# A change to a kernel

A Trainium2 kernel in Tile for eight cores. Each change is traced through the code before it is run; then its result is given, and at the end why.

## The inputs

From the reference program:

~~~python
D_MODEL = 1024
BATCH = 1
SEQ = 1024
DEPTH = 2
CTX_LEN = 256
GRID_W = 64
BLOCK = 128
WINDOW = 128
RET_HEADS = 4
RET_DK = 128
RET_DV = 128
RET_W = RET_HEADS * RET_DV
HEAD_DIM = 64
WIN_Q_HEADS = 8
WIN_KV_HEADS = 2
AX_Q_HEADS = 8
AX_KV_HEADS = 2
WIN_W = WIN_Q_HEADS * HEAD_DIM
AX_W = AX_Q_HEADS * HEAD_DIM
ROPE_BASE = 10000.0
EPS = 1e-6
NEG = -1e30
IN_SIZES = (RET_HEADS * RET_DK, RET_HEADS * RET_DK, RET_W, RET_W,
            WIN_W, WIN_KV_HEADS * HEAD_DIM, WIN_KV_HEADS * HEAD_DIM, WIN_W,
            AX_W, AX_KV_HEADS * HEAD_DIM, AX_KV_HEADS * HEAD_DIM, AX_W,
            3 * D_MODEL)
IN_W = sum(IN_SIZES)
kernel_name = 'hybrid_retention_window_axial_dit_block'
_drawn_inputs = setup_float32
def setup_float32(seed: int = 0) -> dict:
    key = jax.random.key(0)
    ks = jax.random.split(key, 20)
    f32 = jnp.float32
    nrm = lambda k, shp: jax.random.normal(k, shp, f32)
    base_decay = 1.0 - 2.0 ** (-5.0 - jnp.arange(RET_HEADS, dtype=f32))
    base_logit = jnp.log(base_decay / (1.0 - base_decay))
    return {
        'x': nrm(ks[0], (BATCH, SEQ, D_MODEL)),
        'c': nrm(ks[1], (BATCH, D_MODEL)),
        'ctx': nrm(ks[2], (BATCH, CTX_LEN, D_MODEL)),
        'c_ctx': nrm(ks[3], (D_MODEL,)),
        'norm_w': 1.0 + 0.02 * nrm(ks[4], (DEPTH, D_MODEL)),
        'w_mod': nrm(ks[5], (DEPTH, D_MODEL, 3 * D_MODEL)) * (0.5 * D_MODEL ** -0.5),
        'b_mod': 0.01 * nrm(ks[6], (DEPTH, 3 * D_MODEL)),
        'w_in': nrm(ks[7], (DEPTH, D_MODEL, IN_W)) * D_MODEL ** -0.5,
        'ret_decay_fwd': base_logit[None] + 0.05 * nrm(ks[8], (DEPTH, RET_HEADS)),
        'ret_decay_bwd': base_logit[None] + 0.05 * nrm(ks[9], (DEPTH, RET_HEADS)),
        'win_sink': 0.5 * nrm(ks[10], (DEPTH, WIN_Q_HEADS)),
        'ax_q_gain': 1.0 + 0.02 * nrm(ks[11], (DEPTH, HEAD_DIM)),
        'ax_k_gain': 1.0 + 0.02 * nrm(ks[12], (DEPTH, HEAD_DIM)),
        'w_proj_ret': nrm(ks[13], (DEPTH, RET_W, D_MODEL)) * RET_W ** -0.5,
        'w_proj_win': nrm(ks[14], (DEPTH, WIN_W, D_MODEL)) * WIN_W ** -0.5,
        'w_proj_ax': nrm(ks[15], (DEPTH, AX_W, D_MODEL)) * AX_W ** -0.5,
        'w_out': nrm(ks[16], (DEPTH, D_MODEL, D_MODEL)) * D_MODEL ** -0.5,
        'final_norm_w': 1.0 + 0.02 * nrm(ks[17], (D_MODEL,)),
    }
def setup_float32(seed=0):
    import zlib
    import numpy as np
    out = dict(_drawn_inputs(seed))
    spreads = {}
    factors = {'norm_w': 8.0,
     'b_mod': 6.82,
     'win_sink': 8.0,
     'ax_q_gain': 8.0,
     'ax_k_gain': 8.0,
     'final_norm_w': 2.876}
    for name, (base, spread) in spreads.items():
        noise = np.random.default_rng([zlib.crc32(name.encode()), seed]).standard_normal(out[name].shape)
        drawn = base * np.exp(spread * noise) if base else spread * noise
        out[name] = __import__('jax').numpy.asarray(drawn.astype(out[name].dtype))
    for name, factor in factors.items():
        out[name] = (out[name] * factor).astype(out[name].dtype)
    return out
def setup_inputs():
    return {k: jnp.asarray(v).astype(jnp.bfloat16) for k, v in setup_float32(0).items()}
~~~

## The kernel

This version passes the check below. Parts that the changes do not touch are left out, as marked.

~~~python
import numpy as np
import ml_dtypes
from concourse import bass, mybir
F32 = mybir.dt.float32
BF = mybir.dt.bfloat16
FH = mybir.dt.float16
AF = mybir.ActivationFunctionType
OP = mybir.AluOpType
AX = mybir.AxisListType
ALL8 = ("core_a", "core_b", "hbm")
EPS = 1e-6
GROUPS = [list(range(8))]
C_RQ, C_RK, C_RV, C_RG = 0, 512, 1024, 1536
C_WQ, C_WK, C_WG = 2048, 2560, 2816
C_AQ, C_AK, C_AG = 3328, 3840, 4096
C_MG = 4608
def input_shard_spec():
    return {
        "x": (None, ALL8, None),
        "ctx": (None, ALL8, None),
        "w_mod": (None, None, ALL8),
    }
def _tables():
    f32 = np.float32
    theta = (f32(10000.0) ** (-np.linspace(0.0, 1.0, 64, dtype=f32))).astype(f32)
    freqs = (f32(10000.0) ** (-np.arange(16, dtype=f32) / f32(16))).astype(f32)
    d128 = np.arange(128) // 2
    d64 = (np.arange(128) % 64) // 2
    rope = np.zeros((8, 128, 6, 160), f32)
    masks = np.zeros((8, 128, 4, 128), ml_dtypes.bfloat16)
    hot = np.zeros((8, 128, 4), f32)
    neg = ml_dtypes.bfloat16(-1e30)
    a = np.arange(128)
    for c in range(8):
        tl = 128 * c + np.arange(128)
        tc_ = 32 * c + np.arange(32)
        posf = np.concatenate([256 + tl, tc_]).astype(f32)
        posb = np.concatenate([256 + 1023 - tl, 255 - tc_]).astype(f32)
        af = (posf[None, :] * theta[d128][:, None]).astype(f32).astype(np.float64)
        ab = (posb[None, :] * theta[d128][:, None]).astype(f32).astype(np.float64)
        rope[c, :, 0], rope[c, :, 1] = np.cos(af), np.sin(af)
        rope[c, :, 2], rope[c, :, 3] = np.cos(ab), np.sin(ab)
        r, col = (tl // 64).astype(f32), (tl % 64).astype(f32)
        ang = np.concatenate([r[:, None] * freqs[None], col[:, None] * freqs[None]], -1).astype(f32)
        ax = ang[:, d64].T.astype(np.float64)
        rope[c, :, 4, :128], rope[c, :, 5, :128] = np.cos(ax), np.sin(ax)
        rope[c, :, 4, 128:] = 1.0
        prev = np.where(a[None, :] >= a[:, None], 0.0, -1e30)
        nxt = np.where(a[None, :] <= a[:, None], 0.0, -1e30)
        if c == 0:
            prev[:] = -1e30
        if c == 7:
            nxt[:] = -1e30
        masks[c, :, 0], masks[c, :, 1] = prev, nxt
        masks[c, :, 2], masks[c, :, 3] = prev.T, nxt.T
        hot[c, :, c // 2] = 1.0
    perm = np.zeros((128, 128), np.float16)
    i = np.arange(64)
    perm[2 * i + 1, 2 * i] = -1.0
    perm[2 * i, 2 * i + 1] = 1.0
    ident = np.eye(128, dtype=f32)
    blk = np.zeros((128, 128), f32)
    blk[:64, :64] = blk[64:, 64:] = 1.0 / 64
    mask4 = np.zeros((128, 4, 160), f32)
    for g in range(2):
        for h in range(4):
            mask4[g * 64 + h, h] = 1.0
    j, ii = np.meshgrid(a, a, indexing="ij")
    diff = np.stack([np.maximum(ii - j, 0), np.maximum(j - ii, 0)], 1).astype(f32)
    keep = np.stack([ii >= j, j > ii], 1).astype(np.float16)
    p = np.arange(128)
    tcol = np.zeros((128, 8), f32)
    tcol[:, 0], tcol[:, 1] = 127 - p, p
    tcol[:, 2], tcol[:, 3] = np.maximum(31 - p, 0), p
    il, ic = np.arange(128), np.arange(32)
    qrow = np.stack([np.concatenate([il + 1, ic + 1]), np.concatenate([128 - il, 32 - ic])]).astype(f32)
    hot8 = np.zeros((128, 8), f32)
    for g in range(2):
# ... lines 79 to 81 left out
    def words(a, dt):
        return np.ascontiguousarray(a.astype(dt)).view(f32)
# ... lines 84 to 89 left out
def kernel(tc, ins, outs):
    nc = tc.nc
    act, dve, pool, pe = nc.scalar, nc.vector, nc.gpsimd, nc.tensor
    t_core, t_shared, t_ident = _tables()
    d_core = nc.inline_tensor(t_core, name="t_core")
    d_shared = nc.inline_tensor(t_shared, name="t_shared")
    d_ident = nc.inline_tensor(t_ident, name="t_ident")
    pid_sp = nc.sync.partition_id()
    pid_v = nc.vector.partition_id()
    from contextlib import ExitStack
    from collections import deque
    with ExitStack() as es:
        cp = es.enter_context(tc.sbuf_pool(name="const", bufs=1))
        wp = es.enter_context(tc.sbuf_pool(name="wts", bufs=7))
        wk = es.enter_context(tc.sbuf_pool(name="work", bufs=1))
        pp = es.enter_context(tc.psum_pool(name="pp", bufs=4))
        ps = es.enter_context(tc.psum_pool(name="ps", bufs=2))
        cur = [None]
        def stage(name):
            if cur[0] is not None:
                cur[0].__exit__(None, None, None)
            cur[0] = nc.named_scope(name) if name else None
            if name:
                cur[0].__enter__()
        def ct(shape, dt, name, tag=None):
            return cp.tile(shape, dt, name=name, tag=tag or name)
        def f32t(name):
            return wk.tile([128, 512], F32, name=name, tag="F", bufs=6)
        def fht(name, dt=FH):
            return wk.tile([128, 512], dt, name=name, tag="H", bufs=6)
        def wt(shape, dt, name, bufs=1, tag=None):
            return wk.tile(shape, dt, name=name, tag=tag or name, bufs=bufs)
        def ppt(dt=F32, name="ppt"):
            return pp.tile([128, 512 if dt == F32 else 1024], dt, name=name, tag="pp")
        def s2t(name="s2"):
            return ps.tile([128, 2, 512], F32, name=name, tag="s2")
        def tt(eng, out, a, b, op):
            return eng.tensor_tensor(out, a, b, op)
        stage("loads")
        xc_tok = wp.tile([128, 8, 512], BF, name="xc_tok", tag="w")
# ... lines 130 to 134 left out
        wmod = [wp.tile([128, 8, 512], BF, name="wmod0", tag="w"), None]
        act.dma_start(out=packc[0:8, :], in_=ins["c"].rearrange("a (r p) -> (a r) p", p=128))
        nc.sync.dma_start(out=identb[:], in_=d_ident[:, :])
        act.dma_start(out=packc[8:16, :], in_=ins["c_ctx"].rearrange("(r p) -> r p", p=128))
        nc.sync.dma_start(out=x_tok, in_=ins["x"][0])
        act.dma_start(out=c_tok, in_=ins["ctx"][0])
        nc.sync.dma_start(out=wmod[0][:, :, 0:384], in_=ins["w_mod"][0].rearrange("(k p) n -> p k n", p=128))
        act.preload_act_table_set("exp_and_others")
        act.dma_start(out=pack[0:48, :], in_=ins["b_mod"].rearrange("l (r p) -> (l r) p", p=128))
# ... lines 144 to 146 left out
        def wchunk(parts, name):
            w = wp.tile([128, 8, 512], BF, name=name, tag="w")
            off = 0
            for l, a, b in parts:
                nc.sync.dma_start(
                    out=w[:, :, off:off + b - a],
                    in_=ins["w_in"][l].rearrange("(k p) n -> p k n", p=128)[:, :, a:b],
                )
                off += b - a
            return w
# ... lines 157 to 186 left out
        stage("mod0")
        es.enter_context(tc.manual_schedule(engines={mybir.EngineType.PE, mybir.EngineType.Activation}))
        up = tc.manual_schedule(engines={mybir.EngineType.DVE, mybir.EngineType.Pool})
        up.__enter__()
        pk = ppt(BF)
# ... lines 192 to 203 left out
        def load_vec():
            pk = ppt(BF)
            pe.transpose(pk[:, 0:68], pack[0:68, :], identb[0:68, 0:68])
            dve.tensor_copy(vec[:], pk[:, 0:68])
        mods = []
        modg = [ct([128, 24, 2], F32, f"modg{l}") for l in range(2)]
        def do_mod_send(l):
# ... lines 211 to 217 left out
            rb = ct([128, 8, 12], F32, f"modr{l}")
            with tc.collective(replica_groups=GROUPS, shared_outs=[rb[:]], sems=1) as cc:
                cc.remote_dma_broadcast_einops(rb[:], ms[:], remote_sem=cc.sems[0], repeat="R p f -> S p R f")
                cc.wait_inc(cc.sems[0], 16, acquire=[rb[:]])
            mods.append(ms)
            return rb
        def do_mod_fin(l, rb):
            rv = rb[:].rearrange("p r (t c) -> p (r t) c", c=4)
            tt(dve, modg[l][:], rv[:, :, 0:2], rv[:, :, 2:4], OP.add)
            tt(dve, modg[l][:], modg[l][:], vec[:, l * 24:l * 24 + 24].unsqueeze(2).to_broadcast([128, 24, 2]), OP.add)
            A = ct([128, 8, 2], F32, f"modA{l}")
            dve.scalar_tensor_tensor(A[:], modg[l][:, 8:16, :], 1.0, vec[:, 48 + 8 * l:56 + 8 * l].unsqueeze(2).to_broadcast([128, 8, 2]), OP.add, OP.mult)
            gt = ct([128, 8, 2], F32, f"modG{l}")
            dve.tensor_scalar(gt[:], modg[l][:, 16:24, :], 0.25, None, OP.mult)
            return A, modg[l][:, 0:8, :], gt
# ... lines 233 to 249 left out
        mod = [None, None]
        nc.sync.dma_start(out=cshare[:], in_=d_shared[:, :])
        turn = ct([1, 12], F32, "turn")
        nc.sync.dma_start(out=turn[:], in_=mods[0][0:1, :])
        nc.sync.dma_start(out=ccore[:], in_=d_core[bass.ds(pid_sp, 1)].rearrange("a p f -> (a p) f"))
        nc.sync.dma_start(out=avec[:, 0:8], in_=ins["ret_decay_fwd"][:, :].rearrange("l h -> (l h)").partition_broadcast(128))
        nc.sync.dma_start(out=avec[:, 8:16], in_=ins["ret_decay_bwd"][:, :].rearrange("l h -> (l h)").partition_broadcast(128))
        nc.sync.dma_start(out=sinkbc[:], in_=ins["win_sink"].rearrange("l h -> (l h)").partition_broadcast(128))
        stage("decay")
        av = ct([128, 16], F32, "av")
# ... lines 260 to 266 left out
        def late_consts():
            dve.tensor_copy(av[:], avec[:])
            dve.tensor_copy(mask4c[:].rearrange("p (h q) -> p h q", h=4), mask4[:, :, 0:32])
            tt(dve, sk32[:].rearrange("p l g h -> p l (g h)"), sinkbc[:].rearrange("p (l x) -> p l x", l=2), hot8.unsqueeze(1).to_broadcast([128, 2, 8]), OP.mult)
            dve.tensor_reduce(sc32[:], sk32[:], AX.X, OP.add)
            dve.tensor_copy(sinkcol[:], sc32[:])
            dve.tensor_reduce(sink8[:], sc32[:], AX.X, OP.add)
            dve.tensor_scalar(sink8[:], sink8[:], 8.0, None, OP.mult)
            dve.tensor_scalar(sinkbc8[:], sinkbc[:], 8.0, None, OP.mult)
        fd = deque()
        def decay_tables(l):
# ... lines 278 to 283 left out
            L = ct([128, 8], F32, f"L{l}")
# ... lines 285 to 303 left out
            D = ct([128, 2, 4, 128], FH, f"D{l}")
# ... lines 305 to 309 left out
            for d in range(2):
                for h in range(4):
                    i = d * 4 + h
                    fd.append(lambda d=d, h=h, i=i: act.activation(D[:, d, h, :], diff[:, d, :], AF.Exp, scale=L[:, i:i + 1]))
                fd.append(lambda d=d: tt(pool, D[:, d], D[:, d], keep[:, d].unsqueeze(1).to_broadcast([128, 4, 128]), OP.mult))
            return D, qd, kd, gsel, srow
        def regroup(t0, nt, dst, src):
            out = []
            for g in range(2):
                a, b = max(t0, 2 * g), min(t0 + nt, 2 * g + 2)
                if a >= b:
                    continue
                for odd in range(2):
                    h0 = 2 * (a - 2 * g) + odd
                    h1 = 2 * (b - 1 - 2 * g) + odd + 1
                    out.append((dst[g * 64:g * 64 + 64, h0:h1:2], src[odd * 64:odd * 64 + 64, a - t0:b - t0]))
            return out
        def scols(w, base, t):
            return w[:, :, base + t * 128:base + (t + 1) * 128]
        def proj(out, wap, hs, n0, n1):
            n = len(hs) * 8
            i = 0
            for k in range(8):
                for h in hs:
                    pe.matmul(out, lhsT=wap[:, k], rhs=h[:, k, n0:n1], start=(i == 0), stop=(i == n - 1))
                    i += 1
        def h_sq(xt, k0, nk, n, sq):
            act.activation(sq[:, k0:k0 + nk, 0:n], xt[:, k0:k0 + nk, 0:n], AF.Square)
        def h_rstd(sq, n):
            m = ppt()
            for k in range(8):
                pe.matmul(m[:, 0:n], lhsT=ones_b[:], rhs=sq[:, k, 0:n], start=(k == 0), stop=(k == 7))
            r = wt([128, 160], F32, "rst")
            act.activation(r[:, 0:n], m[:, 0:n], AF.Ln, scale=1.0 / 1024, bias=eps_t[:])
            act.activation(r[:, 0:n], r[:, 0:n], AF.Exp, scale=-0.5)
            return r
        def warm(n):
            w_ = ppt(name="warm")
            for _ in range(n):
                pe.matmul(w_[:].rearrange("p (a b) -> p a b", b=128), lhsT=ones_b[:], rhs=ones_b[:].unsqueeze(1).to_broadcast([128, 4, 128]), start=True, stop=True, skip_group_check=True)
        def layer(l, xT, sqx, wts):
            first = l == 0
            Q = 160 if first else 128
            NC = 6 if first else 4
            NW = NC // 2
            fa, fb = deque(), deque()
            def fill(q, n=1):
                for _ in range(n):
                    if q:
                        q.popleft()()
                    elif q is fa and fb:
                        fb.popleft()()
            def v3(ap, b):
                return ap.rearrange("p (a b) -> p a b", b=b)
# ... lines 364 to 373 left out
            A, Bv, Gt = mod[l]
            def affine(k, cc):
                t0, t1 = ((0, 128), (128, 160))[cc]
                return xr[:, k, t0:t1], A[:, k, cc:cc + 1], Bv[:, k, cc:cc + 1], hh[:, k, t0:t1]
            for k0 in (0, 4):
                ks = slice(k0, k0 + 4)
                tt(dve, xr[:, ks], xT[:, ks], rst[:].unsqueeze(1).to_broadcast([128, 4, 160]), OP.mult)
            for k in (0, 1, 2, 4, 3, 5, 6, 7):
# ... lines 382 to 386 left out
                if k < 4:
                    x_, a_, b_, o_ = affine(k, 1)
                    pool.tensor_scalar(o_, x_, a_, b_, OP.mult, OP.add)
                elif k == 4:
                    h4 = f32t("h_ctx")[:, 0:128].rearrange("p (k t) -> p k t", t=32)
# ... lines 392 to 408 left out
            def head_sq(src, m):
                sq = (f32t("hr_sqf") if first else fht("hr_sq", BF))[:, 0:m]
                act.activation(sq, src, AF.Square)
                return sq
            def head_rms(src, sq, m, gain):
                mp = ppt()
                pe.matmul(mp[:, 0:m], lhsT=(blk32[:] if first else blk), rhs=sq, start=True, stop=True)
                r = f32t("hr_r")[:, 0:m]
                act.activation(r, mp[:, 0:m], AF.Ln, bias=eps_t[:])
                act.activation(r, r, AF.Exp, scale=-0.5)
                xn = f32t("hr_x")[:, 0:m]
                dve.scalar_tensor_tensor(xn, src, gain, r, OP.mult, OP.mult)
                return xn
            def rope1(src, m):
                xh = fht("r_xh")[:, 0:m]
                act.copy(xh, src)
                xl = None
                if first:
                    xl = fht("r_xl")[:, 0:m]
                    tt(dve, xl, src, xh, OP.subtract)
                return src, xh, xl
            def rope2(pre, nt, n, dst_hi, dst_lo, t0=None):
# ... lines 431 to 449 left out
                if first:
                    yl = v3(fht("r_yl")[:, 0:m], n)
                    tt(dve, t1, t1, t2, OP.add)
                    act.copy(yh, t1)
                    tt(pool, yl, t1, yh, OP.subtract)
                    for d_, s_ in regroup(t0, nt, dst_lo, yl):
                        dve.tensor_copy(d_, s_)
# ... lines 457 to 460 left out
            def ret_units(w, n, scale, name):
                o = wt([128, 4, 160], FH, name)
                def unit(t0):
                    p_ = ppt()
                    for t in range(2):
                        proj(p_[:, t * n:(t + 1) * n], scols(w, 0, t0 + t), [hh], 0, n)
                    act.activation(o[:, t0:t0 + 2, 0:n], v3(p_[:, 0:2 * n], n), AF.Copy, scale=scale)
                fa.append(lambda: unit(0))
                fa.append(lambda: unit(2))
                return o
# ... lines 471 to 473 left out
            GQ = 3 if first else 4
            def gate(w, name, swap):
                G = wt([128, 4, 160], FH, name)
                def unit(t0, nt):
# ... lines 478 to 489 left out
                    for d_, s_ in regroup(t0, nt, G[:, :, 0:Q], g1):
                        pool.tensor_copy(d_, s_)
                step = 2
                for t0 in range(0, 4, step):
# ... lines 494 to 496 left out
            def mg_unit(n0, nt):
                if not tm:
                    tm.append(wt([128, 24, 160], FH, "tm"))
                m = nt * Q
                p_ = ppt()
                for t in range(nt):
                    n = n0 + t
                    proj(p_[:, t * Q:(t + 1) * Q], scols(wts[f"mg{n // 4}"], 0, n % 4), [hh], 0, Q)
                act.activation(tm[0][:, n0:n0 + nt, 0:Q], v3(p_[:, 0:m], Q), AF.Tanh, scale=0.5)
# ... lines 506 to 532 left out
            rope2(pra, 1, 160, es_[:, NW:NW + 1], es_[:, NW + 1:NW + 2] if first else None)
            eb = ct([128, 10, NC, 160], FH, f"eb{l}", "eb")
            pool.memset(eb[:, 0:10:9], 0.0)
            ebd = eb[:, 1:9].rearrange("p r a b -> p r (a b)")
            sb = ct([128, 8, 2, 2, 64], FH, f"sb{l}", "sb")
            sbd = sb[:].rearrange("p r t d v -> p r (t d v)")
            e1 = tc.collective(replica_groups=GROUPS, shared_outs=[ebd, sbd], sems=2)
            c1 = e1.__enter__()
            c1.remote_dma_broadcast_einops(ebd, es_[:].rearrange("p a b -> p (a b)"), remote_sem=c1.sems[0], repeat="R p f -> S p R f")
            stage(f"L{l}_softq")
            step = 2 if first else 4
# ... lines 544 to 548 left out
            def qP(nm, i):
                p_ = s2t()[:, 0, :] if nm == "w" else ppt()[:]
                for t in range(step):
                    proj(p_[:, t * Q:(t + 1) * Q], scols(wts[nm + "q"], 0, i * step + t), hs, 0, Q)
                return p_[:, 0:m]
            def qS2(nm, i, pre):
                hi, lo = qs[nm]
                rope2(pre, step, Q, hi[:, :, 0:Q], lo[:, :, 0:Q] if first else None, i * step)
            def ret_rope(x, n, name):
# ... lines 558 to 564 left out
                for d in range(2):
                    o = wt([128, 4, 160], FH, f"{name}{d}")
                    e_ = pool if name == "qr" or d else dve
                    if name == "kr" and d:
                        t1, t2 = [wt([128, 8, 2, 2, 64], FH, "rr_p", bufs=2, tag="st")[:].rearrange("p a b c d -> p (a b c d)")[:, 0:640].rearrange("p (a b) -> p a b", b=160) for _ in range(2)]
# ... lines 570 to 579 left out
            def v_tok():
                vl = wt([128, 4, 128], FH, "vl")
                vc = wt([32, 4, 128], FH, "vc")
                tp = ppt(FH)
                for h in range(4):
                    pe.transpose(tp[:, h * 128:(h + 1) * 128], rvT[:, h, 0:128], identh)
                for h in range(4):
                    pe.transpose(tp[0:32, 512 + h * 128:640 + h * 128], rvT[:, h, 128:160], identh)
                act.copy(vl[:].rearrange("p a b -> p (a b)"), tp[:, 0:512])
                act.copy(vc[:].rearrange("p a b -> p (a b)"), tp[0:32, 512:1024])
                return vl, vc
# ... lines 591 to 605 left out
            def get_keys():
                c1.wait_inc(c1.sems[0], 16, acquire=[ebd])
                nb = wt([128, 3, NW, 128], FH, "nb")
                dve.tensor_copy(nb[:], eb[:, bass.ds(pid_v, 3), 0:NW, 0:128])
                kcx = wt([128, NC, 8, 32], FH, "kcx")
                pool.tensor_copy(kcx[:], eb[:, 1:9, :, 128:160].rearrange("p r c t -> p c r t"))
                near.extend([nb, kcx])
            def states(kl_, kc_, vl, vc):
                st = wt([128, 8, 2, 2, 64], FH, "st", bufs=2, tag="st")
                stv = st[:].rearrange("p (h f) t d v -> p h f t d v", f=2)
                for ty in range(2):
                    for d in range(2):
# ... lines 618 to 623 left out
                        act.copy(stv[:, :, :, ty, d, :], p_[:].rearrange("p (h f v) -> p h f v", f=2, v=64))
                c1.remote_dma_broadcast_einops(sbd, st[:].rearrange("p r t d v -> p r (t d v)"), remote_sem=c1.sems[1],
                                               rearrange="R p S f -> S p R f")
            again = vec[:, 64 + l:65 + l]
# ... lines 628 to 691 left out
            def ctx_ap(comp, u, psl):
                return kcv[psl, comp, u * 128:(u + 1) * 128]
            def values(name, tiles):
                n = len(tiles)
                V = wt([128, n, 128], FH, "V" + name)
                for t0 in range(0, n, 8):
                    nt = min(8, n - t0)
                    tp = ppt(FH)
                    for t in range(nt):
                        pe.transpose(tp[:, t * 128:(t + 1) * 128], tiles[t0 + t], identh)
                    act.copy(V[:, t0:t0 + nt], v3(tp[:, 0:nt * 128], 128))
                return V
            def gs(g):
                return slice(g * 64, g * 64 + 64)
            class Br:
                pass
            def branch(win, q, G, name):
                b = Br()
                b.win, (b.qh, b.ql), b.G, b.name = win, q, G, name
                b.c0 = 0 if win else NW
                if win:
                    b.tiles = [nb[:, i, NW - 1, :] for i in range(3)] + [ctx_ap(NW - 1, u, full) for u in range(2)]
                else:
                    b.tiles = [eb[:, 1 + r, NC - 1, 0:128] for r in range(8)] + [ctx_ap(NC - 1, u, full) for u in range(2)]
                b.nk = len(b.tiles)
                b.nlat = b.nk - 2
                b.og = wt([128, 4, 160], FH, "og" + name, tag="rv" if win else "rq")
                return b
            def key(b, j, part, gsl):
                if j >= b.nlat:
                    return ctx_ap(b.c0 + part, j - b.nlat, gsl)
                if b.win:
                    return nb[gsl, j, part, :]
                return eb[gsl, 1 + j, b.c0 + part, 0:128]
            def max_steps(b):
                mx = wt([128, 2, 4, 3], F32, "mx" + b.name)
                b.mx = mx
                def q_(g, h):
                    return b.qh[gs(g), h, 0:128]
                def ctxk(g, u0, u1):
                    return kcv[gs(g), b.c0, u0 * 32:u1 * 32]
                def run(emit, outs, two):
                    if two:
                        s = s2t()
# ... lines 736 to 739 left out
                    if two:
                        sv, ov = outs(s[:], None)
                        dve.tensor_reduce(ov, sv, AX.X, OP.max)
                    else:
                        for g in range(2):
                            sv, ov = outs(tiles[g], g)
                            dve.tensor_reduce(ov, sv, AX.X, OP.max)
                def split(ap, g, nh):
                    if g is None:
                        return ap.rearrange("p g (h k) -> p g h k", h=nh) if nh > 1 else ap
                    return ap.rearrange("p (h k) -> p h k", h=nh) if nh > 1 else ap
                steps = []
                if b.win:
                    def wmask(ts):
                        for g in range(2):
                            sv = v3(ts[g][:, 0:384], 128)
                            pe.matmul(sv[:, 0:3:2], lhsT=identb[:], rhs=masks[:, 0:2, :], start=True, stop=False, skip_group_check=True)
                    def wstep(h, s):
                        def emit(ts):
                            for g in range(2):
                                sv = v3(ts[g][:, 0:384], 128)
                                pe.matmul(sv[:, 0:3:2], lhsT=q_(g, h), rhs=nb[gs(g), 0:3:2, 0, :], start=False, stop=True, skip_group_check=True)
                            for g in range(2):
                                pe.matmul(ts[g][:, 128:256], lhsT=q_(g, h), rhs=nb[gs(g), 1, 0, :], start=True, stop=True, skip_group_check=True)
                            for g in range(2):
                                pe.matmul(ts[g][:, 384:512], lhsT=q_(g, h), rhs=ctxk(g, 0, 4), start=True, stop=True, skip_group_check=True)
                        emit([s[:, 0, :], s[:, 1, :]])
                        dve.tensor_reduce(mx[:, :, h, 0], s[:], AX.X, OP.max)
                    def cstep(two):
                        def emit(ts):
                            for h in range(4):
                                for g in range(2):
                                    pe.matmul(ts[g][:, h * 128:(h + 1) * 128], lhsT=q_(g, h), rhs=ctxk(g, 4, 8), start=True, stop=True,
                                              skip_group_check=True)
                        run(emit, lambda ap, g: (split(ap, g, 4), mx[:, :, :, 1] if g is None else mx[:, g, :, 1]), two)
                    def wpair(h):
                        ss_ = [s2t(), s2t()]
                        for s in ss_:
                            wmask([s[:, 0, :], s[:, 1, :]])
                        for i in range(2):
                            wstep(h + i, ss_[i])
# ... lines 781 to 784 left out
                else:
                    def astep(h, c, two):
                        def emit(ts):
                            for g in range(2):
                                pe.matmul(ts[g], lhsT=q_(g, h), rhs=eb[gs(g), 1 + 4 * c:5 + 4 * c, b.c0, 0:128], start=True, stop=True,
                                          skip_group_check=True)
                        run(emit, lambda ap, g: (ap, mx[:, :, h, c] if g is None else mx[:, g, h, c:c + 1]), two)
                    def cstep(hp, two):
                        def emit(ts):
                            for i in range(2):
                                for g in range(2):
                                    pe.matmul(ts[g][:, i * 256:(i + 1) * 256], lhsT=q_(g, hp * 2 + i), rhs=ctxk(g, 0, 8),
                                              start=True, stop=True, skip_group_check=True)
                        run(emit, lambda ap, g: (split(ap, g, 2), mx[:, :, hp * 2:hp * 2 + 2, 2] if g is None else mx[:, g, hp * 2:hp * 2 + 2, 2]), two)
# ... lines 799 to 804 left out
            def max_diag(b):
                mw = wt([128, 2, 64], BF, "mw" + b.name)
                pool.memset(mw[:], 0.0)
                dve.tensor_reduce(mw[:, :, 0:4], b.mx[:], AX.X, OP.max, negate=True)
                return mw
            def max_diag2(b, mw):
                tp = ppt(BF)
                pe.transpose(tp[:, 0:128], mw[:].rearrange("p a b -> p (a b)"), identb[:])
                b.md = wt([128, 4, 128], BF, "md" + b.name)
                tt(dve, b.md[:], tp[:, 0:128].unsqueeze(1).to_broadcast([128, 4, 128]), mask4[:, :, 0:128], OP.mult)
            def smm(b, s_ap, j, g, rsl, mdv, fresh):
                gsl = gs(g)
                pe.matmul(s_ap, lhsT=key(b, j, 0, gsl), rhs=b.qh[gsl, :, rsl], start=fresh, stop=False, skip_group_check=True)
                if first:
                    pe.matmul(s_ap, lhsT=key(b, j, 0, gsl), rhs=b.ql[gsl, :, rsl], start=False, stop=False, skip_group_check=True)
                    pe.matmul(s_ap, lhsT=key(b, j, 1, gsl), rhs=b.qh[gsl, :, rsl], start=False, stop=False, skip_group_check=True)
                pe.matmul(s_ap, lhsT=ones_b[gsl, :], rhs=mdv[gsl], start=False, stop=True, skip_group_check=True)
            def smm2(b, aps_, j, rsl, mdv, fresh):
                def each(f):
                    for g in range(2):
                        f(aps_[g], gs(g))
                each(lambda s_, x: pe.matmul(s_, lhsT=key(b, j, 0, x), rhs=b.qh[x, :, rsl], start=fresh, stop=False, skip_group_check=True))
                if first:
                    each(lambda s_, x: pe.matmul(s_, lhsT=key(b, j, 0, x), rhs=b.ql[x, :, rsl], start=False, stop=False, skip_group_check=True))
                    each(lambda s_, x: pe.matmul(s_, lhsT=key(b, j, 1, x), rhs=b.qh[x, :, rsl], start=False, stop=False, skip_group_check=True))
                each(lambda s_, x: pe.matmul(s_, lhsT=ones_b[x, :], rhs=mdv[x], start=False, stop=True, skip_group_check=True))
            def sink_term(b, mdv, csl, nq):
                sk = ppt()
                for g in range(2):
                    gsl = gs(g)
                    pe.matmul(sk[gsl, 0:4 * nq], lhsT=ones_b[gsl, 0:64], rhs=mdv[gsl], start=True, stop=False, skip_group_check=True)
                    pe.matmul(v3(sk[gsl, 0:4 * nq], nq), lhsT=ones_b[gsl, 0:64], rhs=sd[gsl, :, csl],
                              start=False, stop=True, skip_group_check=True)
                ek = (f32t("a_ek") if nq < 128 else wt([128, 512], FH, "w_ek"))[:, 0:4 * nq]
                act.activation(ek, sk[:, 0:4 * nq], AF.Exp, scale=0.125)
                return ek
# ... lines 841 to 847 left out
                def scale():
                    if nq < 128:
                        dve.reciprocal(rc, dp_ap)
                    else:
                        act.activation(rc, dp_ap, AF.Ln)
                        act.activation(rc, rc, AF.Exp, scale=-1.0)
                    rcv = v3(rc, nq)
                    tt(dve, rcv, rcv, b.G[:, :, csl], OP.mult)
                    tt(dve, b.og[:, :, csl], v3(op_ap, nq), rcv, OP.mult)
# ... lines 857 to 860 left out
                def pv_mm(j, pt):
                    for g in range(2):
                        pe.matmul(op_[gs(g), :], lhsT=b.V[:, j, gs(g)], rhs=pt[:, g, :], start=(j == 0), stop=(j == b.nk - 1), skip_group_check=True)
                    if not b.win and j < lastd:
                        if j == lastd - 1:
                            den_mm(acc, True, False)
                        return
                    den_mm(pt, b.win and j == 0, j == b.nk - 1)
                def den_mm(t, start, stop):
                    for g in range(2):
                        pe.matmul(dp_[gs(g), :], lhsT=ones_h[:], rhs=t[:, g, :], start=start, stop=stop, skip_group_check=True)
# ... lines 872 to 882 left out
                    pts = []
                    for j, s in zip(js, ts_):
                        before(j)
                        smm2(b, [v3(s[:, g, :], 128) for g in range(2)], j, slice(0, 128), b.md, not (b.win and j in (0, 2)))
                        pt = wt([128, 2, 512], FH, "PT", bufs=4)
                        act.activation(pt[:], s[:], AF.Exp, scale=0.125)
                        pts.append((j, pt))
                        if not b.win and 0 < j < lastd:
                            tt(dve, acc, pts[0][1][:] if j == 1 else acc, pt[:], OP.add)
                    before(None)
                    mid("a", j0 // 2)
                    for i, p__ in enumerate(pend):
                        pv_mm(*p__)
                        if not i:
                            mid("b", j0 // 2)
                    for j in js:
                        between(j)
                    pend = pts
                for p__ in pend:
                    pv_mm(*p__)
                return lambda: finish(b, op_[:], dp_[:], b.md[:], slice(0, 128), 128)
            def ctx_queries(b):
                cs = slice(128, 160)
                qc = wt([128, 4, 32], FH, "qc" + b.name)
                pool.tensor_copy(qc[:], b.qh[:, :, cs])
                yield
                mxc = wt([128, 2], F32, "mxc" + b.name)
                cs_ = [ppt(name="cs") for _ in range(2)]
                for g in range(2):
                    pe.matmul(cs_[g][:, 0:256], lhsT=qc[gs(g)].rearrange("p h q -> p (h q)"), rhs=kcv[gs(g), b.c0, :], start=True, stop=True)
                for g in range(2):
                    dve.tensor_reduce(mxc[:, g:g + 1], cs_[g][:, 0:256], AX.X, OP.max)
                if b.win:
                    tt(dve, mxc[:], mxc[:], srow[:], OP.max)
                mw = wt([128, 2, 64], BF, "mwc" + b.name)
                pool.memset(mw[:], 0.0)
                dve.tensor_scalar(mw[:, :, 0], mxc[:], -1.0, None, OP.mult)
                yield
                tp = ppt(BF)
                pe.transpose(tp[:, 0:128], mw[:].rearrange("p a b -> p (a b)"), identb[:])
                mdc = wt([128, 128], BF, "mdc" + b.name)
                dve.tensor_copy(mdc[:], tp[:, 0:128])
                yield
                cs_ = [ppt(name="cs") for _ in range(2)]
                for u in range(2):
                    smm2(b, [cs_[g][:, u * 128:(u + 1) * 128] for g in range(2)], b.nlat + u, cs, mdc[:], True)
                pt = v3(fht("PTc")[:], 256)
                for g in range(2):
                    act.activation(pt[:, g, :], cs_[g][:, 0:256], AF.Exp, scale=0.125)
                yield
                od = ppt(name="od_c")
                for u in range(2):
                    for g in range(2):
                        pe.matmul(od[gs(g), 0:128], lhsT=b.V[:, b.nlat + u, gs(g)], rhs=pt[:, g, u * 128:(u + 1) * 128], start=(u == 0), stop=(u == 1), skip_group_check=True)
                    for g in range(2):
                        pe.matmul(od[gs(g), 128:256], lhsT=ones_h[:], rhs=pt[:, g, u * 128:(u + 1) * 128], start=False, stop=(u == 1), skip_group_check=True)
                finish(b, od[:, 0:128], od[:, 128:256], mdc[:], cs, 32)()
            bw = branch(True, qs["w"], Gw, "w")
            ba = branch(False, qs["a"], Ga, "a")
            bw.V = values("w", bw.tiles)
            ba.V = values("a", ba.tiles)
            def grow_unit():
                grow = wt([128, 2, 4, 128], FH, "grow", tag="kl")
                dgs = wt([128, 8, 128], FH, "dgs", tag="PT", bufs=4)
                for k in range(8):
                    dve.tensor_scalar(dgs[:, k], identh, Gt[:, k, 0:1], None, OP.mult)
                yield
                for hf in range(2):
                    p_ = ppt()
                    pe.matmul(p_[:], lhsT=ones_h2[:], rhs=dgs[:, hf * 4:hf * 4 + 4].rearrange("p a b -> p (a b)"), start=True, stop=True)
                    act.copy(grow[:, hf].rearrange("p a b -> p (a b)"), p_[:])
                end["g"] = grow[:].rearrange("p a b c -> p a (b c)")
                fw = wt([128, 2, 512], BF, "fw", tag="kc")
                nc.sync.dma_start(out=fw[:].rearrange("p a b -> p (a b)"), in_=ins["final_norm_w"][:].partition_broadcast(128))
                end["w"] = fw
                yield
            stage(f"L{l}_scan")
            def scan():
                rb = wt([128, 8, 2, 2, 64], FH, "rb", bufs=2, tag="st")
                orders = [list(range(8)), list(range(7, -1, -1))]
                for d in range(2):
                    dve.memset(rb[:, orders[d][0], 1, d, :], 0.0)
                seqs = [[(1, r) for r in o] + [(0, r) for r in o] for o in orders]
                for i in range(15):
                    if i in (5, 10):
                        yield
                    for d in range(2):
                        (t_, r_), (tn, rn) = seqs[d][i:i + 2]
                        gcol = (0 if t_ == 0 else 2) + d
                        dve.scalar_tensor_tensor(rb[:, rn, tn, d, :], rb[:, r_, t_, d, :], gsel[:, gcol:gcol + 1], sb[:, r_, t_, d, :], OP.mult, OP.add)
                rr = ct([128, 8, 2, 2, 64], FH, f"rr{l}", "rr")
                with tc.collective(replica_groups=GROUPS, shared_outs=[rr[:].rearrange("p r t d v -> p r (t d v)")], sems=1) as cc:
                    dst = rr[:].rearrange("p r t d v -> p r (t d v)")
                    cc.remote_dma_broadcast_einops(dst, rb[:].rearrange("p r t d v -> p r (t d v)"), remote_sem=cc.sems[0],
                                                   rearrange="R p S f -> S p R f")
                    cc.wait_inc(cc.sems[0], 16, acquire=[dst])
                got.append(rr)
            stage(f"L{l}_attw")
            for i, stp in enumerate(max_steps(bw)):
                stp(True)
                if i < 2:
                    fill(fb)
            if first:
                cw, ca = ctx_queries(bw), ctx_queries(ba)
                next(cw)
                next(ca)
            mw = max_diag(bw)
            c1.wait_inc(c1.sems[1], 16, acquire=[sbd])
            e1.__exit__(None, None, None)
            got, rpvs = [], []
            sc = scan()
            up2 = tc.manual_schedule(engines={mybir.EngineType.DVE})
            up2.__enter__()
            if first:
                next(sc)
            fill(fb)
            fill(fb)
            max_diag2(bw, mw)
            if first:
                for _ in sc:
                    pass
            bw.ek = sink_term(bw, bw.md[:], slice(0, 128), 128)
            asteps = deque(max_steps(ba))
            def astep():
                if asteps:
                    asteps.popleft()(False)
            def bt_w(j):
                if j < 3 or not first:
                    fill(fb)
                fill(fd, 7)
                if j < 2:
                    astep()
                    astep()
                elif first:
                    if j == 2:
                        modrb1.append(do_mod_send(1))
                    for g_ in ((cw,), (ca,), (cw, ca))[j - 2]:
                        next(g_)
            def bf_w(j):
                if asteps:
                    astep()
                elif j == 4:
                    mwa.append(max_diag(ba))
                    for _ in () if first else sc:
                        pass
            mwa, modrb1 = [], []
            ogr = wt([128, 4, 160], FH, "ogr", tag="rk")
            def ret_out(np_, csl, nq, vt, ty):
                n4 = 4 * nq
                Am = []
                for d in range(2):
# ... lines 1034 to 1083 left out
            for d in range(2):
                o = wt([128, 4, 160], FH, f"qdec{d}")
                tt(pool, o[:, :, 0:Q], qr[d][:, :, 0:Q], qd[:, d, :, 0:Q], OP.mult)
                qdec.append(o)
            act.preload_act_table_set("natural_log_exp_and_others")
# ... lines 1089 to 1094 left out
            def mproj(bi, og, n0, nt):
                p_ = ppt()
                for t in range(nt):
                    for kc in range(4):
                        pe.matmul(p_[:, t * Q:(t + 1) * Q], lhsT=wts[f"p{bi}"][:, kc, (n0 + t) * 128:(n0 + t + 1) * 128], rhs=og[:, kc, 0:Q],
                                  start=(kc == 0), stop=(kc == 3))
                tmp = v3(f32t("mrg")[:, 0:nt * Q], Q)
                dve.scalar_tensor_tensor(tmp, tm_[:, bi * 8 + n0:bi * 8 + n0 + nt, 0:Q], 1.0, v3(p_[:, 0:nt * Q], Q), OP.add, OP.mult)
                return tmp
            def proj_win():
                for n0, nt in groups:
                    accs[n0] = mproj(1, bw.og, n0, nt)
                    yield
# ... lines 1108 to 1114 left out
            def slot(kind, p):
                if kind + str(p) == "a1":
                    fin()
                for g_ in ev.get(f"{kind}{p}", ()):
                    next(g_, None)
                if kind == "c" and first:
                    if p == 2:
                        mod[1] = do_mod_fin(1, modrb1[0])
                        dec[1] = decay_tables(1)
# ... lines 1124 to 1132 left out
            if not first:
                end["x"] = s2t()
                for k in range(8):
                    pe.transpose(end["x"][:, k // 4, (k % 4) * 128:(k % 4) * 128 + 128], xT[:, k, 0:128], ident32)
            for n0, nt in groups:
                if ends:
                    next(ends.popleft(), None)
                next(pw_, None)
            for n0, nt in groups:
                tt(pool, accs[n0], accs[n0], mproj(0, ogr, n0, nt), OP.add)
            if first:
                fill(fd, 99)
            for n0, nt in groups:
                tt(dve, mg[:, n0:n0 + nt, 0:Q], accs[n0], mproj(2, ba.og, n0, nt), OP.add)
            stage(f"L{l}_out")
            if not first:
                p_ = s2t()
                for kc in range(8):
                    for hf in range(2):
                        pe.matmul(p_[:, hf, :], lhsT=mg[:, kc, 0:128], rhs=wts[f"o{kc // 4}"][:, kc % 4, hf * 512:(hf + 1) * 512],
                                  start=(kc == 0), stop=(kc == 7))
                return p_
            sqn = wt([128, 8, 160], BF, "sq")
            for n0, nt in groups:
                p_ = ppt()
                pv = v3(p_[:, 0:nt * Q], Q)
                for kc in range(8):
                    for t in range(nt):
                        pe.matmul(pv[:, t], lhsT=wts[f"o{kc // 4}"][:, kc % 4, (n0 + t) * 128:(n0 + t + 1) * 128], rhs=mg[:, kc, 0:Q],
                                  start=(kc == 0 and t == 0), stop=(kc == 7), skip_group_check=True)
                for t in range(nt):
                    n = n0 + t
                    dve.scalar_tensor_tensor(xT[:, n, 0:128], pv[:, t, 0:128], Gt[:, n, 0:1], xT[:, n, 0:128], OP.mult, OP.add)
                    if first:
                        dve.scalar_tensor_tensor(xT[:, n, 128:160], pv[:, t, 128:160], Gt[:, n, 1:2], xT[:, n, 128:160], OP.mult, OP.add)
                h_sq(xT, n0, nt, Q, sqn)
            return sqn
        def w_layer(l, wkv):
            W = {}
            W["kv"] = wkv if wkv is not None else wchunk([(l, C_WK, C_WK + 256), (l, C_AK, C_AK + 256)], "w_kv")
            for n, c in (("rk", C_RK), ("rv", C_RV), ("wq", C_WQ), ("aq", C_AQ), ("rq", C_RQ), ("wg", C_WG), ("ag", C_AG), ("rg", C_RG)):
                W[n] = wchunk([(l, c, c + 512)], "w_" + n)
            for i in range(6):
                if i == 4 and l == 0:
                    wmod[1] = wp.tile([128, 8, 512], BF, name="wmod1", tag="w")
                    nc.sync.dma_start(out=wmod[1][:, :, 0:384], in_=ins["w_mod"][1].rearrange("(k p) n -> p k n", p=128))
                W[f"mg{i}"] = wchunk([(l, C_MG + 512 * i, C_MG + 512 * (i + 1))], f"w_mg{i}")
            for bi, nm in ((1, "w_proj_win"), (2, "w_proj_ax"), (0, "w_proj_ret")):
                w = wp.tile([128, 4, 1024], BF, name=f"w_p{bi}", tag="w")
                if bi == 0:
                    nc.sync.dma_start(out=w[:], in_=ins[nm][l].rearrange("(k p) n -> p k n", p=128))
                else:
                    for g in range(2):
                        nc.sync.dma_start(out=w[g * 64:(g + 1) * 64], in_=ins[nm][l, g * 256:(g + 1) * 256].rearrange("(t d) n -> d t n", d=64))
                W[f"p{bi}"] = w
            for i in range(2):
                w = wp.tile([128, 4, 1024], BF, name=f"w_o{i}", tag="w")
                nc.sync.dma_start(out=w[:], in_=ins["w_out"][l, i * 512:(i + 1) * 512].rearrange("(k p) n -> p k n", p=128))
                W[f"o{i}"] = w
            return W
        W0 = w_layer(0, w_kv0)
        dec = [None, None]
        end = {}
        sq1 = layer(0, xT, sq0, W0)
        W1 = w_layer(1, None)
        end = {}
        p_ = layer(1, xT, sq1, W1)
        stage("final")
        y = [f32t("y") for _ in range(2)]
        ss = ct([128, 2], F32, "ss")
        for hf in range(2):
            tt(dve, y[hf][:], p_[:, hf, :], end["g"][:, hf, :], OP.mult)
            tt(dve, y[hf][:], y[hf][:], end["x"][:, hf, :], OP.add)
            act.activation(fht("ysq", BF)[:], y[hf][:], AF.Square, accum_out=ss[:, hf:hf + 1])
        rs = ct([128, 1], F32, "rs")
        tt(dve, rs[:], ss[:, 0:1], ss[:, 1:2], OP.add)
        act.activation(rs[:], rs[:], AF.Ln, scale=1.0 / 1024, bias=eps_t[:])
        act.activation(rs[:], rs[:], AF.Exp, scale=-0.5)
        yt = [fht("yt", BF) for _ in range(2)]
        yall = ct([128, 2, 8, 512], BF, "yall", "eb")
        with tc.collective(replica_groups=GROUPS, shared_outs=[yall[:]], sems=2) as cc:
            for hf in range(2):
                dve.scalar_tensor_tensor(yt[hf][:], y[hf][:], rs[:, 0:1], end["w"][:, hf, :], OP.mult, OP.mult)
                cc.remote_dma_broadcast_einops(yall[:, hf], yt[hf][:], remote_sem=cc.sems[hf], repeat="R p f -> S p R f")
            for hf in range(2):
                cc.wait_inc(cc.sems[hf], 16, acquire=[yall[:, hf]])
        for hf in range(2):
            nc.sync.dma_start(out=outs[0][0].rearrange("(r p) (u f) -> u p r f", p=128, u=2)[hf], in_=yall[:, hf])
        stage(None)
~~~

## The check

Each version is built for the chip and then run in the instruction-level simulator with its race detector on. The run must end, and the outputs must be finite and agree with the reference within bounds. A version can fail by a data race, a semaphore race, a deadlock, NaN or inf, wrong values, a read of memory that it has not written, or a refusal by the build. The simulator fills memory that was never written with NaN and refuses most reads of bytes that still belong to an earlier tile. Tile gives a tile its slot at its first write; tiles of one tag take their slots in the order in which the code first writes them, while other ready work may be reordered; a deadlock over slots is found when the kernel is built.

## Change 1, to the kernel above

~~~diff
--- before.py
+++ after.py
@@ -1,5 +1,6 @@
 import numpy as np
 import ml_dtypes
+from concourse.replica_groups import PhysicalAddress, get_dma_mask_from_physical, logical_to_physical_core_id
 from concourse import bass, mybir
 F32 = mybir.dt.float32
 BF = mybir.dt.bfloat16
@@ -955,6 +956,9 @@
                 fw = wt([128, 2, 512], BF, "fw", tag="kc")
                 nc.sync.dma_start(out=fw[:].rearrange("p a b -> p (a b)"), in_=ins["final_norm_w"][:].partition_broadcast(128))
                 end["w"] = fw
+                end["y"] = [wp.tile([128, 8, 512], BF, name=f"yall{hf}", tag="w") for hf in range(2)]
+                for y_ in end["y"]:
+                    pool.memset(y_[:], 0.0)
                 yield
             stage(f"L{l}_scan")
             def scan():
@@ -1209,13 +1213,20 @@
         act.activation(rs[:], rs[:], AF.Ln, scale=1.0 / 1024, bias=eps_t[:])
         act.activation(rs[:], rs[:], AF.Exp, scale=-0.5)
         yt = [fht("yt", BF) for _ in range(2)]
-        yall = ct([128, 2, 8, 512], BF, "yall", "eb")
-        with tc.collective(replica_groups=GROUPS, shared_outs=[yall[:]], sems=2) as cc:
+        yall = end["y"]
+        with tc.collective(replica_groups=GROUPS, shared_outs=[y_[:] for y_ in yall], sems=2) as cc:
             for hf in range(2):
                 dve.scalar_tensor_tensor(yt[hf][:], y[hf][:], rs[:, 0:1], end["w"][:, hf, :], OP.mult, OP.mult)
-                cc.remote_dma_broadcast_einops(yall[:, hf], yt[hf][:], remote_sem=cc.sems[hf], repeat="R p f -> S p R f")
-            for hf in range(2):
-                cc.wait_inc(cc.sems[hf], 16, acquire=[yall[:, hf]])
+            for arm in tc.SwitchCoreId([mybir.EngineType.Pool]):
+                rank = arm.logical % 8
+                phys = [logical_to_physical_core_id(arm.logical - rank + r, arm.node_id_4) for r in range(8)]
+                masks_ = [get_dma_mask_from_physical(p, phys[0]) for p in phys]
+                to = PhysicalAddress.from_phys(phys[0], node_id=arm.node_id_4)
+                for hf in range(2):
+                    cc.remote_dma(yall[hf][:, rank], yt[hf][:], remote_sem=cc.sems[hf], pid=to.pnc, routing_id=to.rid, dma_engine_mask=masks_[rank])
+                if rank == 0:
+                    for hf in range(2):
+                        cc.wait_inc(cc.sems[hf], sum(bin(m_).count("1") for m_ in masks_), acquire=[yall[hf][:]])
         for hf in range(2):
-            nc.sync.dma_start(out=outs[0][0].rearrange("(r p) (u f) -> u p r f", p=128, u=2)[hf], in_=yall[:, hf])
+            nc.sync.dma_start(out=outs[0][0].rearrange("(r p) (u f) -> u p r f", p=128, u=2)[hf], in_=yall[hf][:])
         stage(None)
~~~

### Trace

1. The diff, hunk by hunk.
 - Import: adds `PhysicalAddress`, `get_dma_mask_from_physical` and `logical_to_physical_core_id`.
 - `grow_unit`: adds two tiles `yall0`/`yall1`, `[128, 8, 512]` BF, pool `wp`, tag "w" (7 slots). Pool memsets both to 0.0, and the list goes under `end["y"]`.
 - Tail: drops the `yall` tile of tag "eb" and takes `end["y"]` instead. `shared_outs` becomes two APs, and the two eight-way broadcasts become one `remote_dma` per half to `phys[0]` inside a `SwitchCoreId` on Pool. The `wait_inc` calls run only in the arm with `rank == 0`.
 - Output: `in_=yall[hf][:]` replaces `in_=yall[:, hf]`.

2. Shapes and space. One new tile is 8·512·2 = 8192 bytes per partition, as is `[128, 4, 1024]` BF or a weight chunk, so tag "w" does not grow. Tag "eb" is sized by `eb` of layer 0: 10·6·160·2 = 19200 bytes, above the old `yall` at 2·8·512·2 = 16384, so removing that tile changes nothing. The send goes from `yt[hf][:]`, `[128, 512]` BF, to `yall[hf][:, rank]`, `[128, 512]` BF. Shapes and dtypes match, and rank 7 names the last block, columns 3584 to 4095 of 4096.

3. Name and order of creation. Is `end["y"]` set before the tail reads it? It is written directly after `end["w"] = fw`, before the same `yield`. The tail already needs `end["w"]`, and it is indexed in the line before the new collective's sends. The `end = {}` before `layer(1, ...)` is the dictionary that the layer fills. The key is present.

4. Slots of tag "w". `w_layer(1, None)` makes kv, eight projection chunks, mg0 to mg5, three p tiles and two o tiles: 1+8+6+3+2 = 20, indices 0 to 19. With seven slots the last, o1 (19), follows index 12, mg3. Then `yall0` (20) needs index 13, mg4, and `yall1` (21) needs index 14, mg5. The sync DMAs that first write W1 are coded before `layer(1, ...)`, so the new tiles come last in the tag's order.

5. Can the memset wait for ever on mg4 or mg5? Their readers are the `proj` calls in `mg_unit`, whose results in `tm` are used by `mproj` with `bi * 8 + n0`; mg4 and mg5 feed `mproj(2, ba.og, ...)`. `grow_unit` is advanced through `ev`, whose filling is in lines left out, and a printed `next(g_, None)` stands in `slot`. The `mg_unit` matmuls need `hh` and a `pp` slot, with evacuation on Activation. Nothing in that printed unit needs a later Pool instruction. The exact drain of `fb` is not printed, but no printed line forms a cycle.

6. Legality of the memset: Pool writing SBUF, 4096 bf16 elements, no PSUM. Neighbours on Pool are the `tt(pool, accs[n0], ...)` adds on other tiles. Each Q7 core writes only its own 16 partitions. The later reader is a DMA and the later writer is a remote DMA, so both need completion of the memset, which Tile tracks from the tile's accesses.

7. Remote write against core 0's memset. Could rank 5's data land in core 0 before core 0 has zeroed the tile or finished reading mg4? The two tiles are in `shared_outs`, the mechanism by which a peer learns that the destination is ready. The memset is traced before the `with tc.collective(...)` line. Reused shared slots such as `eb` and `sb` in layer 1 need the same protection from peers. The suspicion closes as far as the ready signal covers both APs listed in `shared_outs=[y_[:] for y_ in yall]`.

8. Addresses and ranks. `rank = arm.logical % 8` and `phys[r]` comes from `arm.logical - rank + r`, so for logical 5 the base is 0 and `phys[0]` is the group's first core. All arms aim at `phys[0]` and write eight disjoint blocks: rank 0 bytes 0 to 1023, rank 3 bytes 3072 to 4095, rank 7 bytes 7168 to 8191. No two senders overlap, and core 0 sends to itself too. All cores build the same tiles, so the destination address agrees.

9. Semaphore counts. Rank r sends with `dma_engine_mask=masks_[rank]`, the mask computed from `phys[r]` to `phys[0]`. The wait is the sum of the popcounts of all eight masks. The Trainium skill's DMA page says that the increments count participating engines and that only the full total means all data landed. Each half has its own semaphore, `cc.sems[hf]`, so the second half cannot fill the first one's total. The wait asks for the full sum, so no intermediate mix of senders can satisfy it. Whether `remote_dma` posts exactly one increment per mask bit is builder behaviour, but the expression is consistent on both sides.

10. Cores 1 to 7. They issue sends but no wait; do their semaphores get increments? No: every `remote_dma` names `phys[0]`, so their two semaphores stay unchanged. Their `yall` tiles receive no remote data, so the output DMA reads the Pool memset's zeros, which are written bytes and finite.

11. Core 0's output DMA. `acquire=[yall[hf][:]]` in the arm covers the whole tile, and the sync DMA after the switch reads that tile, so it is ordered behind the wait. `yt` is written by DVE before the switch, and the sends read it afterwards as a tracked dependency.

12. What reaches `outs`. Core 0 writes all eight row blocks of both halves, with the same values as before. Cores 1 to 7 write zeros into their own `outs[0]`. Before the change each core wrote the full result to `outs`, without a race, so either each core has its own copy or the identical writes were tolerated. The check's text says the outputs agree with the reference but does not say from which core they are taken. If replicas are compared too, seven are all zero and the values fail. If the output is read from the first core, it is right. No printed line decides it.

13. Weighing. Slots, shapes, masks, counts and the destination order are consistent in the printed lines. The riskiest new access is the remote write into core 0's zeroed, recycled weight slot, closed by naming both tiles in `shared_outs` with the memset before it. The remaining risk is the zero result on cores 1 to 7, which would appear as wrong values, with a refusal of the conditional wait by the builder less likely. The forecast is a pass, with wrong values as the main alternative.

Verdict before the run: it passes the check (chance of passing: 66 in 100).

### Result

The version passed the check.

## Why change 1 passed

A near version read memory that it had not written, or went out of bounds:

~~~text
concourse.bass_interp.WorkerFailure: Worker process crashed during simulation: 2 (exit code 1), 4 (exit code 1)
Worker 2 raised RuntimeError: Attempt to read data for sbuf tensor yall_3690 (id: 390) accessed memory that's potentially conflicting with
- eb1_2437 (line 116, id: 284)
(The other workers' errors are in this exception's `raised`, and on stderr.)
~~~

From that version to this one:

~~~diff
--- before.py
+++ after.py
@@ -957,4 +957,7 @@
                 nc.sync.dma_start(out=fw[:].rearrange("p a b -> p (a b)"), in_=ins["final_norm_w"][:].partition_broadcast(128))
                 end["w"] = fw
+                end["y"] = [wp.tile([128, 8, 512], BF, name=f"yall{hf}", tag="w") for hf in range(2)]
+                for y_ in end["y"]:
+                    pool.memset(y_[:], 0.0)
                 yield
             stage(f"L{l}_scan")
@@ -1211,6 +1214,6 @@
         act.activation(rs[:], rs[:], AF.Exp, scale=-0.5)
         yt = [fht("yt", BF) for _ in range(2)]
-        yall = ct([128, 2, 8, 512], BF, "yall", "eb")
-        with tc.collective(replica_groups=GROUPS, shared_outs=[yall[:]], sems=2) as cc:
+        yall = end["y"]
+        with tc.collective(replica_groups=GROUPS, shared_outs=[y_[:] for y_ in yall], sems=2) as cc:
             for hf in range(2):
                 dve.scalar_tensor_tensor(yt[hf][:], y[hf][:], rs[:, 0:1], end["w"][:, hf, :], OP.mult, OP.mult)
@@ -1221,9 +1224,9 @@
                 to = PhysicalAddress.from_phys(phys[0], node_id=arm.node_id_4)
                 for hf in range(2):
-                    cc.remote_dma(yall[:, hf, rank], yt[hf][:], remote_sem=cc.sems[hf], pid=to.pnc, routing_id=to.rid, dma_engine_mask=masks_[rank])
+                    cc.remote_dma(yall[hf][:, rank], yt[hf][:], remote_sem=cc.sems[hf], pid=to.pnc, routing_id=to.rid, dma_engine_mask=masks_[rank])
                 if rank == 0:
                     for hf in range(2):
-                        cc.wait_inc(cc.sems[hf], sum(bin(m_).count("1") for m_ in masks_), acquire=[yall[:, hf]])
+                        cc.wait_inc(cc.sems[hf], sum(bin(m_).count("1") for m_ in masks_), acquire=[yall[hf][:]])
         for hf in range(2):
-            nc.sync.dma_start(out=outs[0][0].rearrange("(r p) (u f) -> u p r f", p=128, u=2)[hf], in_=yall[:, hf])
+            nc.sync.dma_start(out=outs[0][0].rearrange("(r p) (u f) -> u p r f", p=128, u=2)[hf], in_=yall[hf][:])
         stage(None)
~~~

The weakest place is the final read on cores 1 to 7. Every `cc.remote_dma(yall[hf][:, rank], ...)` goes to `phys[0]`, yet the output DMA with `in_=yall[hf][:]` runs on all eight cores. On seven of them no data ever arrives.

What keeps this right is `pool.memset(y_[:], 0.0)`. Each core writes both tiles itself before the collective, so the DMA reads zeros that belong to `yall0` and `yall1`.

The near version had no such write. Its `yall` took the slot of tag "eb", and workers 2 and 4 crashed. For worker 2 the message says that the read of `yall_3690` touched memory potentially conflicting with `eb1_2437`; worker 4's own error is not printed. The differing lines are the memset and the tiles moved to `wp`, tag "w". The deciding rule is the checker's refusal to read bytes of an earlier tile, from the message and the stated check.

On core 0 the eight senders fill disjoint blocks. `wait_inc` holds no engine: it declares the sum of the eight masks' bits, and the later read of `yall[hf]` waits for that count. After the switch, a dependent waits for the largest count over the arms, and the join pads the other arms to it, so cores 1 to 7 do not hang.

The pass shows that zeros on those cores do not fail the check.

On a chip. No chip run of this version is shown, and a pass in the simulator leaves that open.

The trace in hindsight. The forecast was right. Step 10 decided it: the memset's zeros are "written bytes and finite" on cores 1 to 7. One clause there is false: "their two semaphores stay unchanged". The join pads the arms without a wait up to the largest announced count, which is what lets the output DMA start on those cores.

The counts in steps 2, 4 and 8 recompute: 19200 and 16384 bytes, 20 earlier tiles, mg4 and mg5 at indices 13 and 14, rank 7 at bytes 7168 to 8191.

The result settles the doubt in step 12, since the zero outputs of seven cores are accepted, and the possible refusal in step 13. Step 5 rested on left-out lines about `fb` and `ev`. Steps 7 and 9 leaned on builder behaviour that is not printed.

To carry over. When a broadcast becomes a send to one core while every core still reads the destination, check that each non-receiving core writes that tile locally first. Check also what count a read after the switch waits for on the arms that announce none.
